# A change to a kernel

A Trainium2 kernel in raw Bass for eight cores. Each change is traced through the code before it is run; then its result is given, and at the end why.

## The inputs

From the reference program:

~~~python
D_MODEL = 1024
BATCH = 4
SEQ = 4096
DEPTH = 1
N_META = 16
CONV_WIDTH = D_MODEL
CONV_KERNEL = 31
POOL_WIDTH = D_MODEL
POOL_WINDOWS = (2, 4, 8, 16)
N_POOL_GROUPS = len(POOL_WINDOWS)
POOL_GROUP_DIM = POOL_WIDTH // N_POOL_GROUPS
N_BRANCHES = 2
D_FF = int(math.ceil(8 * D_MODEL / 3 / 256) * 256)
D_IN = 2 * CONV_WIDTH + POOL_WIDTH + N_BRANCHES * D_MODEL
RMS_EPS = 1e-6
LN_EPS = 1e-5
kernel_name = "hybrid_conv_pool_gated_encoder_block"
def setup_inputs(seed: int = 0) -> dict:
    key = jax.random.key(seed)
    ks = jax.random.split(key, 24)
    f32 = jnp.float32
    L, D = DEPTH, D_MODEL
    def nrm(k, shape, fan_in):
        return jax.random.normal(k, shape, f32) * (fan_in ** -0.5)
    def gain(k, shape):
        return 1.0 + 0.05 * jax.random.normal(k, shape, f32)
    return {
        "x": jax.random.normal(ks[0], (BATCH, SEQ, D), f32),
        "meta_tokens": jax.random.normal(ks[1], (N_META, D), f32),
        "g_mix": gain(ks[2], (L, D)),
        "w_in": nrm(ks[3], (L, D, D_IN), D),
        "b_gate": 0.02 * jax.random.normal(ks[4], (L, N_BRANCHES * D), f32),
        "w_dw": nrm(ks[5], (L, CONV_KERNEL, CONV_WIDTH), CONV_KERNEL),
        "b_dw": 0.02 * jax.random.normal(ks[6], (L, CONV_WIDTH), f32),
        "ln_g": gain(ks[7], (L, CONV_WIDTH)),
        "ln_b": 0.02 * jax.random.normal(ks[8], (L, CONV_WIDTH), f32),
        "w_conv_out": nrm(ks[9], (L, CONV_WIDTH, D), CONV_WIDTH),
        "w_pool": nrm(ks[10], (L, N_POOL_GROUPS, POOL_GROUP_DIM, POOL_GROUP_DIM), POOL_GROUP_DIM),
        "pool_scale": gain(ks[11], (L, POOL_WIDTH)),
        "w_pool_out": nrm(ks[12], (L, POOL_WIDTH, D), POOL_WIDTH),
        "w_o": nrm(ks[13], (L, D, D), D),
        "g_ffn": gain(ks[14], (L, D)),
        "w_ffn_gate": nrm(ks[15], (L, D, D_FF), D),
        "w_ffn_up": nrm(ks[16], (L, D, D_FF), D),
        "w_ffn_down": nrm(ks[17], (L, D_FF, D), D_FF),
        "g_final": gain(ks[18], (D,)),
    }
~~~

## The kernel

This version passes the check below. Parts that the changes do not touch are left out, as marked.

~~~python
import collections
import numpy as np
import concourse.bass as bass
import concourse.mybir as mybir
from concourse.bass_utils import run_bass_kernel_spmd
F32 = mybir.dt.float32
BF16 = mybir.dt.bfloat16
ALU = mybir.AluOpType
AF = mybir.ActivationFunctionType
D = 1024
KC = 8
SEQ = 4096
BATCH = 4
NMETA = 16
DFF = 2816
NFC = DFF // 128
NCORES = 8
TOK = 2048
TT = 512
NB = TOK // TT
HALO = 15
NPC = 5
PW = 416
EXT = NPC * PW
HE = EXT // 2
HP = PW // 2
NG = 16
KW = 31
WINS = (2, 4, 8, 16)
RMS_EPS = 1e-6
LN_EPS = 1e-5
NSLOT = 9
NZT = 21
PIECES = ((0, 256), (256, 256), (512, 256), (768, 416), (1184, 448), (1632, 448))
NX = len(PIECES)
RW = TOK // 2 + 12
RWP = 1040
HALVES = ((0, 1024), (1024, 1024))
S_W = 1040
FD_PARTS = ((0, 0, TT), (1, 0, TT), (2, 0, TT), (3, 0, 256), (3, 256, 256))
(PC_BGA, PC_BGB, PC_PSC, PC_GMIX, PC_GFFN, PC_GFIN) = range(0, 48, 8)
PC_BDW, PC_LNG, PC_LNB = 48, 64, 80
PC_COLS = 96
START = """q00 q01 q03 q02 a00 a01 a02 a03 S0 q11 n00 q10 n01 a10 q12 q13 a11 a12 t00 a13 t02 S1 t01 q23 n10 t03
# ... lines 45 to 48 left out
def window_steps(c):
    return max(1, WINS[c // 2].bit_length() - 1 + (WINS[c // 2] > 2))
def rix(g):
    return g % 2 + (4 if g // 2 == KC - 1 else 2 * (g // 2 % 2))
class Plan:
# ... lines 54 to 59 left out
        self.bg = collections.deque()
# ... lines 61 to 67 left out
    def put(self, *name):
        self.order.append(name)
    def pump(self, n):
        for _ in range(n):
            if self.bg:
                self.step(self.bg.popleft())
# ... lines 74 to 105 left out
    def load(self, n=1):
        for _ in range(n):
            if self.nld < len(self.weights):
                self.put("ld", self.nld)
                self.nld += 1
    def release(self, *names):
        for n in names:
            self.freed.append(n)
            self.load()
    def stage_one(self):
# ... lines 116 to 122 left out
        for t in START.split():
# ... lines 124 to 128 left out
            if k == "t":
                if p == NX - 1:
                    self.release(f"pool{i}")
                self.pump(1)
    def stage_conv(self):
        self.put("setup",)
        for c, h in [(6, 1), (7, 1)] + [(c, h) for c in range(6) for h in range(2)]:
            self.bg.extend(("w", c, h, s) for s in range(window_steps(c)))
        self.vg(0)
        self.put("im", 0)
# ... lines 139 to 143 left out
        for c in range(2, KC):
            self.vg(c)
            self.conv(c - 2)
            if c == KC - 1:
                self.pump(len(self.bg))
            self.put("im", c)
    def windows_done(self, c):
        while ("w", c, 1, window_steps(c) - 1) in self.bg:
            self.step(self.bg.popleft())
    def vg(self, c):
        for p in range(NPC):
            self.put("vg", c, p)
            if p == 2:
                self.put("ao", c, 0)
            self.pump(1)
        self.put("ao", c, 1)
        self.release(f"gate{c}", f"val{c}")
    def conv(self, c):
        self.windows_done(c)
        for g in (2 * c, 2 * c + 1):
            for h in range(2):
                self.put("cv", g, h)
            self.put("acc", g)
            self.pump(2)
            if g + 4 < NG:
                self.put("cw", g + 4)
    def ztile(self, key):
        i, by = self.zfree.popleft()
        self.z[key] = i
        self.zfrom[key] = by
        return i
    def stage_mix(self):
        self.zfree = collections.deque((i, None) for i in range(NZT))
        self.nsub = [0, 0]
        self.conv(6)
        for c in range(2):
            for b in range(NB):
                self.gate("A", c, b)
                self.pump(2)
            self.release(f"gA{c}")
        self.conv(7)
        self.pump(len(self.bg))
        for g in range(4):
            self.put("wps", g)
        self.ztile("po7")
        self.put("po7",)
        for b in range(3):
            self.gate("B", 0, b)
        for h in range(2):
            self.ztile(("mean", h))
            if h:
                self.ztile("rstd")
            self.put("lnst", h)
        self.gate("B", 0, 3)
        self.release("gB0")
        for h in range(2):
            self.put("lnr", h)
        self.bg.extend(("ln", h, g) for h in range(2) for g in range(NG))
        self.fold(0)
        self.gate("B", 1, 0)
        self.pump(2)
        self.gate("B", 1, 1)
        self.pump(2)
        self.fold(1)
        self.gate("B", 1, 2)
        self.pump(2)
        self.fold(2)
        self.gate("B", 1, 3)
        self.pump(2)
        self.release("gB1")
        self.fold(3)
        for c in range(2):
            for b in range(NB):
                self.put("P", c, b)
                self.pump(1)
        for b in range(NB):
            self.gate("A", 2, b)
            self.pump(2)
        self.merge(0, 0)
        self.pooled(2, 0)
        self.merge(0, 1)
        self.pooled(2, 1)
        self.merge(1, 0)
        self.pump(2)
        self.merge(1, 1)
        self.pooled(2, 2)
        self.pooled(2, 3)
        self.release("gA2", "gB2")
        self.pump(len(self.bg) + 4)
        self.merge(0, 2)
        self.merge(0, 3)
        self.release("co0")
        self.merge(1, 2)
        self.merge(1, 3)
        self.release("co1")
        for c in range(3, KC):
            for b in range(NB):
                self.gate("A", c, b)
                self.gate("B", c, b)
                self.put("P", c, b)
                self.merge(c - 1, b)
            self.release(f"gA{c}", f"gB{c}", f"co{c - 1}")
        self.put("xr", 0)
        for b in range(NB):
            self.merge(7, b)
        self.release("co7")
        for b in range(1, NB):
            self.put("xr", b)
    def gate(self, n, c, b):
        self.ztile((n, c, b))
        self.put(n, c, b)
    def pooled(self, c, b):
        while not self.zfree:
            self.pump(1)
        self.gate("B", c, b)
        self.put("P", c, b)
        self.pump(1)
    def merge(self, c, b):
        self.put("C", c, b)
        for n in "AB":
            self.zfree.append((self.z[n, c, b], ("C", c, b)))
    def fold(self, g):
        for ki in range(2):
            for h in range(2):
                self.put("fold", g, ki, h)
        if g < 3:
            self.release(f"wpl{g}", f"po{2 * g}", f"po{2 * g + 1}")
        else:
            self.zfree.append((self.z["po7"], ("fold", 3, 1, 1)))
            self.release("wpl3", "po6")
        self.pump(2)
# ... lines 275 to 340 left out
        self.nth = {}
        kinds = collections.Counter()
        self.tile, self.bank, self.before, self.final = {}, {}, {}, {}
# ... lines 344 to 367 left out
    def __init__(self, engine):
        self.engine = engine
        self.passed = {}
    def wait_ge(self, sem, value):
        if value > self.passed.get(id(sem), 0):
            self.passed[id(sem)] = value
            self.engine.wait_ge(sem, value)
def build_nc():
    nc = bass.Bass("TRN2", target_bir_lowering=False)
    plan = Plan()
    nth, tile, z = plan.nth, plan.tile, plan.z
    def din(name, shape, dt=F32):
        return nc.dram_tensor(name, list(shape), dt, kind="ExternalInput")
# ... lines 381 to 394 left out
    out_d = nc.dram_tensor("out", [NB, 128, KC * TT], F32, kind="ExternalOutput")
    r_d = nc.dram_tensor("rd", [2 * NB, TT], F32, kind="Internal")
    h1_d = nc.dram_tensor("h1d", [NB, 128, KC * TT], F32, kind="Internal")
    a_d = nc.dram_tensor("ad", [KC, 128, 2, HE], BF16, kind="Internal")
    top = nc.sbuf_top
    cur = [(nc.sbuf_base + 63) // 64 * 64]
    def at(name, shape, dt, off):
        t = nc.alloc_sbuf_tensor_at(name, list(shape), dt, offset=off)
        assert off + int(np.prod(shape[1:])) * mybir.dt.size(dt) <= top, (name, off, top)
        return t
    def reserve(nbytes):
        off = cur[0]
        cur[0] += (nbytes + 63) // 64 * 64
        assert cur[0] <= top, (cur[0], top)
        return off
    def alloc(name, shape, dt):
        return at(name, shape, dt, reserve(int(np.prod(shape[1:])) * mybir.dt.size(dt)))
# ... lines 412 to 416 left out
    warm = alloc("warm", [128, 1], F32)
# ... lines 418 to 430 left out
    d_sb = [at(f"d{g}", [128, 2 * TT], F32, oB + (g // 2) * EXT * 4 + (g % 2) * 4096) for g in range(NG)]
# ... lines 432 to 435 left out
    acc_s = at("acc_s", [128, TOK // 2], F32, oW)
    acc_q = at("acc_q", [128, TOK // 2], F32, oW + 4096)
# ... lines 438 to 445 left out
    dsq = [at("dsq0", [128, 2 * TT], F32, oZ + 16640), at("dsq1", [128, 2 * TT], F32, oW + 11776)]
# ... lines 447 to 449 left out
    zt = [at(f"zt{i}", [128, TT], F32, oZ + i * 2048) for i in range(NZT)]
# ... lines 451 to 459 left out
    FDB = NFC * 128 * 2
# ... lines 461 to 465 left out
    ps = [nc.alloc_psum_tensor(f"ps{i}", [128, 512], F32) for i in range(8)]
# ... lines 467 to 479 left out
    t_done = sem("t_done")
    a_sqx, a_rstd, a_psb, a_sg, a_conv, a_tanh, a_ln, a_silu, a_weff, a_sqh, a_rsh, a_gate, a_sqo, a_rso, a_take = (
        sem(f"a_{n}") for n in ("sqx", "rstd", "psb", "sg", "conv", "tanh", "ln", "silu", "weff", "sqh", "rsh", "gate",
                                "sqo", "rso", "take"))
    v_const, v_sqx, v_u, v_hb, v_win, v_a, v_acc, v_ln, v_weff, v_pool, v_merge, v_h1, v_v, v_f, v_h2, v_sumo, v_out = (
        sem(f"v_{n}") for n in ("const", "sqx", "u", "hb", "win", "a", "acc", "ln", "weff", "pool", "merge", "h1", "v",
                                "f", "h2", "sumo", "out"))
    g_sub, g_wps, g_sumh = (sem(f"g_{n}") for n in ("sub", "wps", "sumh"))
    e_rms, e_ln = eps[:, 0:1], eps[:, 1:2]
    def pcc(col, c):
        return pc[:, col + c:col + c + 1]
    def par(ap):
        return ap.rearrange("p (e x) -> p e x", e=2)
    def alt(ap):
        return ap.rearrange("p (x e) -> p e x", e=2)
    def w(name, k):
        return (po7 if name == "po7" else slot[plan.slot[name]])[:, k * 128:(k + 1) * 128]
    def wps(g, km):
        return slot[plan.slot[f"wpl{g}"]][:, km * 512:km * 512 + 256]
    def bank(key):
        if key in (("lm", 0), ("lq", 0)):
            return ps[6 if key[0] == "lm" else 7]
        return ps[plan.bank[key]]
    def normed(p, i):
        return 4 * nth["n", p, i // 4] - 3 + i % 4
    def full(p):
        return 4 * max(nth["n", p, 0], nth["n", p, 1])
    def adds_x(p, i):
        return nth["a", p, i] + sum(1 for q in (("q", 0, 2), ("q", 0, 3)) if plan.order.index(q) < plan.order.index(("a", p, i)))
    def squares_x(p, h):
        return nth["q", p, h] - sum(1 for q in (("q", 0, 2), ("q", 0, 3)) if plan.order.index(q) < plan.order.index(("q", p, h)))
    W_AT = {}
    for t in plan.order:
        if t[0] == "w":
            n = 3 if t[2] and t[3] == window_steps(t[1]) - 1 and WINS[t[1] // 2] > 2 else 1
            W_AT[t] = max(W_AT.values(), default=0) + n
    def windows(c):
        return W_AT["w", c, 1, window_steps(c) - 1]
    def ln_at(h, g):
        n = 2
        for t in plan.order:
            if t[0] == "ln":
                n += (2 if t == ("ln", 1, 0) else 0) + (1 if t[2] in far(t[1]) else 2)
                if t == ("ln", h, g):
                    return n
    def far(h):
        return [g for g in range(NG) if (g % 3 if h else g % 2)]
    LN_ALL = max(ln_at(1, g) for g in range(NG))
    def sumh(b, c):
        return 7 * b + c
    def sumo(n, c):
        return 7 * n + c
    def freed(key):
        k = key[0]
        if k == "t":
            return a_psb, nth[key]
        if k == "gt":
            return a_sg, nth[("vg",) + key[1:]]
        if k == "vl":
            return v_a, nth[("vg",) + key[1:]]
        if k == "cv":
            return a_conv, 2 * nth[key]
        if k in "AB":
            return a_tanh, TANH[key]
        if k == "P":
            return v_pool, nth[key]
        if k == "C":
            return v_merge, 2 * nth[key] - 1
        if k == "fold":
            return (v_weff, (nth[key] + 1) // 2) if key[3] else (a_weff, (nth[key] + 1) // 2)
        if k == "lm":
            return a_ln, 4
        if k == "lq":
            return v_ln, 2
        if k == "wo":
            return v_h1, nth[key]
        if k == "fg":
            return a_gate, nth[("gu",) + key[1:]]
        if k == "fu":
            return v_f, nth[("gu",) + key[1:]]
        if k == "fd":
            return v_h2, nth[key]
    TANH = {}
    for t in plan.order:
        if t[0] in "AB":
            TANH[t] = len(TANH) + 1
    def z_free(key):
        by = plan.zfrom[key]
        if by is None:
            return v_acc, 30
        if by[0] == "C":
            return v_merge, 2 * nth[by]
        if by[0] == "ln":
            return v_ln, ln_at(1, NG - 1) if by[1] else ln_at(0, NG - 1)
        if by[0] == "lncopy":
            return v_ln, ln_at(0, NG - 1) + 2
        return t_done, tile[by]
    def u_cols(b):
        x0 = (HALO + b % 2) // 2 + (b // 2) * TT
        return lambda k: uT[:, k, 1 - b % 2, x0:x0 + TT]
    def tensor(e):
        q = Queue(e)
        def empty(key):
            if plan.before[key] is not None:
                s, v = freed(plan.before[key])
                q.wait_ge(s, v)
        def loaded(name):
            if name == "po7":
                q.wait_ge(d_po7, 16)
            else:
                q.wait_ge(d_slot[plan.slot[name]], plan.loads[name])
        def chain(out, pairs):
            for i, (lhsT, rhs) in enumerate(pairs):
                m = e.matmul(out, lhsT=lhsT, rhs=rhs, start=i == 0, stop=i == len(pairs) - 1)
            m.then_inc(t_done, 1)
        def chain_of(out, pair):
            for i in range(KC):
                lhsT, rhs = pair(i)
                m = e.matmul(out, lhsT=lhsT, rhs=rhs, start=i == 0, stop=i == KC - 1)
            m.then_inc(t_done, 1)
        for t in plan.order:
# ... lines 601 to 613 left out
                def pair(i):
                    q.wait_ge(v_u, normed(p, i))
                    return w(f"pool{c}", i), uT[:, i, :, o // 2:(o + n) // 2]
                chain_of(par(bank(t)[:, 0:n]), pair)
            elif k == "vg":
# ... lines 619 to 621 left out
                for key, name in ((("gt", c, p), f"gate{c}"), (("vl", c, p), f"val{c}")):
                    loaded(name)
                    empty(key)
                    chain(par(bank(key)[:, 0:PW]), [(w(name, i), uT[:, i, :, sl]) for i in range(KC)])
            elif k == "cv":
                _, g, h = t
                q.wait_ge(d_cw[g % 4], 16 * (g // 4 + 1))
# ... lines 629 to 642 left out
            elif k == "P":
                _, c, b = t
                q.wait_ge(v_win, max(W_AT.values()))
                empty(t)
                def pair(i):
                    q.wait_ge(a_weff if c < 4 else v_weff, i + 1)
                    return weff[:, i, c * 128:(c + 1) * 128], mT[:, i, b % 2, (b // 2) * TT:(b // 2 + 1) * TT]
                chain_of(bank(t)[:], pair)
            elif k == "C":
                _, c, b = t
                loaded(f"co{c}")
                empty(t)
                def pair(i):
                    q.wait_ge(d_rg[b // 2][i], 32)
                    return w(f"co{c}", i), actT[i][b]
                chain_of(bank(t)[:], pair)
            elif k == "lnst":
                h = t[1]
                tok = slice(h * TT, (h + 1) * TT)
                q.wait_ge(d_pmask, 16)
                for key, src in ((("lm", h), acc_s), (("lq", h), acc_q)):
                    q.wait_ge(v_acc, 29 if src is acc_s else 30)
                    if h:
                        empty(key)
                    chain(bank(key)[:], [(pmask[:], src[:, tok])])
            elif k == "fold":
                _, g, ki, h = t
                loaded(f"po{2 * g}")
                loaded(f"po{2 * g + 1}")
                q.wait_ge(g_wps, 2 * (g + 1))
                empty(t)
                po = [po7 if (g, km) == (3, 1) else slot[plan.slot[f"po{2 * g + km}"]] for km in range(2)]
                chain(bank(t)[:], [(wps(g, km)[:, ki * 128:(ki + 1) * 128], po[km][:, h * 512:(h + 1) * 512])
                                   for km in range(2)])
            elif k == "wo":
                _, b, c = t
                loaded(f"wo{c}")
                empty(t)
                def pair(i):
                    q.wait_ge(v_merge, 2 * nth["C", i, b])
                    return w(f"wo{c}", i), mrg[i][b]
                chain_of(bank(t)[:], pair)
            elif k == "rs":
                n = t[1]
                q.wait_ge(g_sumh, sumh(n, 7))
                q.wait_ge(v_ln, LN_ALL)
                q.wait_ge(a_rsh, max(2 * n - 1, 0))
                chain(ps[6][:], [(ones[:], ac1[n % 2][:])])
            elif k == "gu":
                _, j, b = t
                tok = slice(b * TT, (b + 1) * TT)
                for key, name in ((("fg", j, b), f"fg{j}"), (("fu", j, b), f"fu{j}")):
                    loaded(name)
                    empty(key)
                    def pair(i):
                        q.wait_ge(v_v, KC * b + i + 1)
                        return w(name, i), vT[:, i, tok]
                    chain_of(bank(key)[:], pair)
            elif k == "fd":
# ... lines 702 to 707 left out
            elif k == "sp":
                n = t[1]
                m = FD_PARTS[n][2]
                if n < 4:
                    q.wait_ge(v_sumo, sumo(n, 7))
                    q.wait_ge(a_rso, max(2 * n - 1, 0))
                    for j in range(4):
                        i = e.matmul(ps[6][32 * j:32 * j + 32, 0:m // 4], lhsT=ones[:, 0:32],
# ... lines 716 to 725 left out
    def scalar(e):
        q = Queue(e)
        def act(out, in_, func, bias=None, scale=1.0):
            if bias is None:
                return e.activation(out=out, in_=in_, func=func, scale=scale)
            return e.activation(out=out, in_=in_, func=func, scale=scale, bias=bias)
        q.wait_ge(v_const, 3)
        act(warm[:], e_rms, AF.Ln, bias=e_rms)
        for t in plan.order:
            k = t[0]
            if k == "q":
                _, p, h = t
                if p > 0 or h < 2:
                    o, n = PIECES[p]
                    q.wait_ge(d_x[p], 16)
                    act(sqx[:, 2 * h:2 * h + 2, o:o + n], xb[p][:, 2 * h:2 * h + 2, :], AF.Square).then_inc(a_sqx, 1)
            elif k == "S":
                p = t[1]
                st = ps[6][:, 0:PIECES[p][1]]
                q.wait_ge(t_done, tile[t])
                act(st, st, AF.Ln, bias=e_rms).then_inc(a_rstd, 1)
                q.wait_ge(a_rstd, 2 * p + 1)
                if p > 0:
                    q.wait_ge(v_u, full(p - 1))
                act(ps[7][:, 0:PIECES[p][1]], st, AF.Exp, scale=-0.5).then_inc(a_rstd, 1)
            elif k == "t":
                _, p, c = t
                o, n = PIECES[p]
                q.wait_ge(t_done, tile[t])
                act(alt(psb[c][:, o:o + n]), par(bank(t)[:, 0:n]), AF.Copy).then_inc(a_psb, 1)
            elif k == "vg":
                _, c, p = t
                key = ("gt", c, p)
                q.wait_ge(t_done, tile[key])
                q.wait_ge(v_a, max(nth[t] - (2 if p else 1), 0))
                act(sg[p % 2][:], bank(key)[:, 0:PW], AF.Sigmoid).then_inc(a_sg, 1)
            elif k == "cv":
                _, g, h = t
                tok = slice(h * TT, (h + 1) * TT)
                bd = pc[:, PC_BDW + g:PC_BDW + g + 1]
                q.wait_ge(t_done, tile[t])
                q.wait_ge(v_win, windows(g // 2))
                act(d_sb[g][:, tok], bank(t)[:], AF.Identity, bias=bd).then_inc(a_conv, 1)
                if g > 1:
                    q.wait_ge(v_acc, 2 * (g - 2))
                act((acc_q if g == 0 else dsq[g % 2])[:, tok], bank(t)[:], AF.Square, bias=bd).then_inc(a_conv, 1)
            elif k in "AB":
                _, c, b = t
                q.wait_ge(t_done, tile[t])
                q.wait_ge(v_hb, 1)
                if plan.zfrom[t] is not None or z[t] >= 8:
                    q.wait_ge(*z_free(t))
                col = c + (KC if k == "B" else 0)
                act(zt[z[t]][:], bank(t)[:], AF.Tanh, bias=hb[:, col:col + 1], scale=0.5).then_inc(a_tanh, 1)
            elif k == "fold":
                _, g, ki, h = t
                if h == 0:
                    q.wait_ge(t_done, max(tile[t], tile["lq", 1]))
                    q.wait_ge(a_ln, 8)
                    act(weff[:, 2 * g + ki, 0:512], bank(t)[:], AF.Copy).then_inc(a_weff, 1)
            elif k == "lnst":
                h = t[1]
                tok = slice(h * TT, (h + 1) * TT)
                q.wait_ge(t_done, tile["lq", h])
                act(acc_q[:, tok], bank(("lm", h))[:], AF.Square).then_inc(a_ln, 1)
                act(zt[z["mean", h]][:], bank(("lm", h))[:], AF.Copy).then_inc(a_ln, 1)
            elif k == "lnr":
                h = t[1]
                tok = slice(h * TT, (h + 1) * TT)
                q.wait_ge(v_ln, h + 1)
                act(acc_q[:, tok], acc_q[:, tok], AF.Ln, bias=e_ln).then_inc(a_ln, 1)
                q.wait_ge(a_ln, 5 + 2 * h)
                act(zt[z["rstd"]][:] if h else ps[7][:], acc_q[:, tok], AF.Exp, scale=-0.5).then_inc(a_ln, 1)
            elif k == "si":
                _, h, c = t
                q.wait_ge(v_ln, ln_at(h, 2 * c + 1))
                for g in (2 * c, 2 * c + 1):
                    act(actX[g][h], d_sb[g][:, h * TT:(h + 1) * TT], AF.Silu, bias=pc[:, PC_LNB + g:PC_LNB + g + 1],
                        scale=pc[:, PC_LNG + g:PC_LNG + g + 1]).then_inc(a_silu, 1)
            elif k == "wo":
                _, b, c = t
                q.wait_ge(v_h1, nth[t])
                if c == 0:
                    if b > 1:
                        q.wait_ge(t_done, tile["rs", b - 2])
                    out = ac1[b % 2]
                else:
                    if c > 3:
                        q.wait_ge(g_sumh, sumh(b, c - 3))
                    elif b > 0:
                        q.wait_ge(g_sumh, sumh(b - 1, {1: 7, 2: 5, 3: 6}[c]))
                    out = sq1[c % 3]
                act(out[:], h1b[b][:, c, :], AF.Square).then_inc(a_sqh, 1)
            elif k == "rs":
                n = t[1]
                q.wait_ge(t_done, tile[t])
                q.wait_ge(g_sumh, sumh(min(n + 1, NB - 1), 6))
                act(sq1[0][:], ps[6][:], AF.Ln, bias=e_rms).then_inc(a_rsh, 1)
                q.wait_ge(a_rsh, 2 * n + 1)
                if n > 0:
                    q.wait_ge(v_v, KC * n)
                act(ps[7][:], sq1[0][:], AF.Exp, scale=-0.5).then_inc(a_rsh, 1)
            elif k == "gu":
                _, j, b = t
                key = ("fg", j, b)
                q.wait_ge(t_done, tile[key])
                if nth[t] > 3:
                    q.wait_ge(v_f, nth[t] - 3)
                act(sgf[(nth[t] - 1) % 3][:], bank(key)[:], AF.Silu).then_inc(a_gate, 1)
            elif k == "fd":
                _, n, c = t
# ... lines 837 to 842 left out
                else:
# ... lines 844 to 847 left out
                    out = sq1[c % 3]
                act(out[:, 0:m], h2b[b % 3][:, c, o:o + m], AF.Square).then_inc(a_sqo, 1)
            elif k == "sp":
                n = t[1]
                m = FD_PARTS[n][2]
                q.wait_ge(t_done, tile[t])
                if n < 4:
                    if n > 0:
                        q.wait_ge(d_r[0], 16 * n)
                    act(rq[0][:, 0:m // 4], ps[6][:, 0:m // 4], AF.Ln, bias=e_rms).then_inc(a_rso, 1)
                    q.wait_ge(a_rso, 2 * n + 1)
                    act(rq[1][:, 0:m // 4], rq[0][:, 0:m // 4], AF.Exp, scale=-0.5).then_inc(a_rso, 1)
                else:
                    q.wait_ge(v_sumo, sumo(n, 6))
                    act(sq1[0][:, 0:m], ps[6][:, 0:m], AF.Ln, bias=e_rms).then_inc(a_rso, 1)
                    q.wait_ge(a_rso, 2 * n + 1)
                    q.wait_ge(v_out, KC * n)
                    act(ps[7][:, 0:m], sq1[0][:, 0:m], AF.Exp, scale=-0.5).then_inc(a_take, 1)
            elif k == "on":
                n = t[1]
                if n < 4:
                    m = FD_PARTS[n][2]
                    q.wait_ge(d_r[1], 16 * (n + 1))
                    if n > 0:
                        q.wait_ge(v_out, KC * n)
                    act(ps[7][:, 0:m], rb[:, 0:m], AF.Copy).then_inc(a_take, 1)
    def vector(e):
        q = Queue(e)
        def tt(out, a, b, op):
            return e.tensor_tensor(out=out, in0=a, in1=b, op=op)
        def stt(out, a, s, b, op0, op1):
            return e.scalar_tensor_tensor(out=out, in0=a, scalar=s, in1=b, op0=op0, op1=op1)
# ... lines 880 to 882 left out
        done = collections.Counter()
        used = [0, 0]
        def window(c, half, s):
# ... lines 886 to 893 left out
            if wd == 2:
                tt(m, alt(psb[c][:, lo:lo + n]), own, ALU.subtract).then_inc(v_win, 1)
                done["win"] += 1
                return
# ... lines 898 to 901 left out
            if s < window_steps(c) - 1:
                width -= 1 << s
                q.wait_ge(v_win, max(used[s % 2], done["win"] if s else 0))
                used[(s + 1) % 2] = done["win"] + 1
                tt(s12[s % 2][:, 0:width], src[:, 0:width], src[:, 1 << s:(1 << s) + width], ALU.add).then_inc(v_win, 1)
                done["win"] += 1
                return
            q.wait_ge(v_win, done["win"])
            stt(m, alt(src), 1.0 / wd, own, ALU.mult, ALU.subtract).then_inc(v_win, 1)
            done["win"] += 1
            used[(s + 1) % 2] = done["win"] + half
            if half:
                tt(tmp8[:], src[:, n - 8:n], invc[:, g * 8:(g + 1) * 8], ALU.mult).then_inc(v_win, 1)
                q.wait_ge(v_win, done["win"] + 1)
                tt(mT[:, c, :, TOK // 2 - 4:TOK // 2], alt(tmp8[:]), alt(psb[c][:, HALO + TOK - 8:HALO + TOK]),
                   ALU.subtract).then_inc(v_win, 1)
                done["win"] += 2
        for t in plan.order:
            k = t[0]
            if k == "q":
                _, p, h = t
                if p == 0 and h >= 2:
                    o, n = PIECES[p]
                    x = xb[p][:, 2 * h:2 * h + 2, :]
                    q.wait_ge(d_x[p], 16)
                    tt(sqx[:, 2 * h:2 * h + 2, o:o + n], x, x, ALU.mult).then_inc(v_sqx, 1)
            elif k == "a":
                _, p, i = t
# ... lines 930 to 937 left out
                elif i == 2:
                    q.wait_ge(v_sqx, max(adds_x(p, 0), adds_x(p, 1)))
                else:
                    q.wait_ge(v_sqx, adds_x(p, 2))
                out = sqx[:, a:a + m, o:o + n]
                tt(out, out, sqx[:, b:b + m, o:o + n], ALU.add).then_inc(v_sqx, 1)
            elif k == "n":
                _, p, h = t
# ... lines 946 to 948 left out
                for i in range(4 * h, 4 * h + 4):
                    stt(uT[:, i, :, o // 2:(o + n) // 2], par(xb[p][:, i, :]), pcc(PC_GMIX, i), par(ps[7][:, 0:n]),
                        ALU.mult, ALU.mult).then_inc(v_u, 1)
            elif k == "w":
                if t[2]:
                    q.wait_ge(d_invc, 16)
                window(*t[1:])
            elif k == "setup":
                e.tensor_scalar(out=hb[:], in0=pc[:, PC_BGA:PC_BGA + 16], scalar1=0.5, scalar2=None,
                                op0=ALU.mult).then_inc(v_hb, 1)
            elif k == "vg":
                _, c, p = t
                sl = slice(p * HP, (p + 1) * HP)
                q.wait_ge(t_done, tile["vl", c, p])
                q.wait_ge(a_sg, nth[t])
                if c > 1:
                    q.wait_ge(d_ad[2 * (c % 2) + (p > 2)], 16 * (c // 2))
                tt(aT[c % 2][:, :, sl], par(bank(("vl", c, p))[:, 0:PW]), par(sg[p % 2][:]), ALU.mult).then_inc(v_a, 1)
            elif k == "acc":
                g = t[1]
                if g > 0:
                    q.wait_ge(a_conv, 2 * nth["cv", g, 1])
                    q.wait_ge(v_acc, max(2 * (g - 1) - 1, 0))
                    tt(acc_s[:], d_sb[0][:] if g == 1 else acc_s[:], d_sb[g][:], ALU.add).then_inc(v_acc, 1)
                    q.wait_ge(v_acc, 2 * (g - 1))
                    tt(acc_q[:], acc_q[:], dsq[g % 2][:], ALU.add).then_inc(v_acc, 1)
            elif k == "lnst":
                h = t[1]
                tok = slice(h * TT, (h + 1) * TT)
                q.wait_ge(t_done, tile["lq", h])
                q.wait_ge(a_ln, 2 * h + 1)
                tt(acc_q[:, tok], bank(("lq", h))[:], acc_q[:, tok], ALU.subtract).then_inc(v_ln, 1)
                done["ln"] += 1
            elif k == "ln":
                _, h, g = t
                if h == 1 and g == 0:
                    q.wait_ge(a_ln, 8)
                    q.wait_ge(v_ln, done["ln"])
                    e.tensor_copy(out=ps[6][:], in_=zt[z["mean", 1]][:]).then_inc(v_ln, 1)
                    e.tensor_copy(out=ps[7][:], in_=zt[z["rstd"]][:]).then_inc(v_ln, 1)
                    done["ln"] += 2
                    q.wait_ge(v_ln, done["ln"])
                d = d_sb[g][:, h * TT:(h + 1) * TT]
                if g in far(h):
                    q.wait_ge(g_sub, nth["sub", h, g])
                else:
                    tt(d, d, ps[6][:], ALU.subtract).then_inc(v_ln, 1)
                    done["ln"] += 1
                    q.wait_ge(v_ln, done["ln"])
                q.wait_ge(a_ln, 6 + 2 * h)
                tt(d, d, ps[7][:], ALU.mult).then_inc(v_ln, 1)
                done["ln"] += 1
            elif k == "fold":
                _, g, ki, h = t
                if h:
                    q.wait_ge(t_done, max(tile[t], tile["lq", 1]))
                    if g == 1:
                        q.wait_ge(a_ln, 8)
                    e.tensor_copy(out=weff[:, 2 * g + ki, 512:1024], in_=bank(t)[:]).then_inc(v_weff, 1)
            elif k == "P":
                _, c, b = t
                zb = zt[z["B", c, b]][:]
                q.wait_ge(t_done, tile[t])
                q.wait_ge(a_tanh, TANH["B", c, b])
                stt(zb, zb, 1.0, bank(t)[:], ALU.add, ALU.mult).then_inc(v_pool, 1)
            elif k == "C":
                _, c, b = t
                za, zb = zt[z["A", c, b]][:], zt[z["B", c, b]][:]
                q.wait_ge(t_done, tile[t])
                q.wait_ge(a_tanh, TANH["A", c, b])
                stt(za, za, 1.0, bank(t)[:], ALU.add, ALU.mult).then_inc(v_merge, 1)
                q.wait_ge(v_pool, nth["P", c, b])
                q.wait_ge(v_merge, 2 * nth[t] - 1)
                tt(mrg[c][b], za, zb, ALU.add).then_inc(v_merge, 1)
            elif k == "wo":
                _, b, c = t
                h = h1b[b][:, c, :]
                q.wait_ge(t_done, tile[t])
                q.wait_ge(d_xr[b], 16)
                stt(h, bank(t)[:], 0.5, h, ALU.mult, ALU.add).then_inc(v_h1, 1)
            elif k == "vn":
                _, b, c = t
                q.wait_ge(a_rsh, 2 * (b + 1))
                q.wait_ge(v_h1, nth["wo", b, c])
                stt(vT[:, c, b * TT:(b + 1) * TT], h1b[b][:, c, :], pcc(PC_GFFN, c), ps[7][:], ALU.mult,
                    ALU.mult).then_inc(v_v, 1)
            elif k == "gu":
# ... lines 1036 to 1039 left out
                if j < 12:
                    q.wait_ge(d_h1[(0, 1, 3)[j // 4]], 16)
                tt(fT[j][:, b * TT:(b + 1) * TT], bank(key)[:], sgf[(nth[t] - 1) % 3][:], ALU.mult).then_inc(v_f, 1)
            elif k == "fd":
                _, n, c = t
# ... lines 1045 to 1047 left out
                q.wait_ge(d_h2[b % 3], 16 * (b // 3 + 1))
                tt(x, bank(t)[:, 0:m], x, ALU.add).then_inc(v_h2, 1)
                if c > 0 and (n, c) != (4, KC - 1):
                    a = ac1[n % 2][:, 0:m]
                    q.wait_ge(a_sqo, nth[t])
                    q.wait_ge(v_sumo, sumo(n, c - 1))
                    tt(a, a, sq1[c % 3][:, 0:m], ALU.add).then_inc(v_sumo, 1)
            elif k == "on":
                n = t[1]
# ... lines 1057 to 1059 left out
                for c in range(KC):
                    x = h2b[b % 3][:, c, o:o + m]
                    stt(x, x, pcc(PC_GFIN, c), ps[7][:, 0:m], ALU.mult, ALU.mult).then_inc(v_out, 1)
    def gpsimd(e):
        q = Queue(e)
# ... lines 1065 to 1073 left out
        for t in plan.order:
# ... lines 1075 to 1088 left out
            elif k == "ao":
                _, c, h = t
                sl = slice(3 * HP, HE) if h else slice(0, 3 * HP)
                i = 2 * (c % 2) + h
                q.wait_ge(v_a, nth["vg", c, 4 if h else 2])
                q.wait_ge(d_ad[i], 16 * (c // 2))
                e.dma_start(out=a_d.ap()[c][:, :, sl], in_=aT[c % 2][:, :, sl]).then_inc(d_ad[i], 16)
            elif k == "cw":
                g = t[1]
                if g < 4:
                    q.wait_ge(v_u, KC * NX)
                else:
                    q.wait_ge(t_done, tile["cv", g - 4, 1])
                    q.wait_ge(d_cw[g % 4], 16 * (g // 4))
                e.dma_start(out=cw[g % 4][:].rearrange("p j q m -> p (j q m)"), in_=cw_d.ap()[g]).then_inc(d_cw[g % 4], 16)
            elif k == "wps":
                g = t[1]
                q.wait_ge(d_slot[plan.slot[f"wpl{g}"]], plan.loads[f"wpl{g}"])
                for km in range(2):
                    src = slotf[plan.slot[f"wpl{g}"]][:, km * 256:(km + 1) * 256]
                    e.tensor_scalar(out=wps(g, km), in0=src, scalar1=pcc(PC_PSC, 2 * g + km),
                                    scalar2=0.5 if WINS[g] == 2 else None, op0=ALU.mult,
                                    **({"op1": ALU.mult} if WINS[g] == 2 else {})).then_inc(g_wps, 1)
            elif k == "po7":
                q.wait_ge(v_acc, 30)
                e.dma_start(out=po7[:], in_=w_po.ap()[7]).then_inc(d_po7, 16)
            elif k == "sub":
                _, h, g = t
                d = d_sb[g][:, h * TT:(h + 1) * TT]
                q.wait_ge(a_ln, 2 * h + 2)
                e.tensor_tensor(out=d, in0=d, in1=zt[z["mean", h]][:], op=ALU.subtract).then_inc(g_sub, 1)
            elif k == "xr":
                b = t[1]
                if b == 0:
                    q.wait_ge(t_done, tile["P", 7, 3])
                    e.dma_start(out=h1b[0][:].rearrange("p k t -> p (k t)"), in_=xr_d.ap()[0]).then_inc(d_xr[0], 16)
            elif k == "wo":
                _, b, c = t
                if c > 0:
                    a = ac1[b % 2][:]
                    q.wait_ge(a_sqh, nth[t])
                    q.wait_ge(g_sumh, sumh(b, c - 1))
                    e.tensor_tensor(out=a, in0=a, in1=sq1[c % 3][:], op=ALU.add).then_inc(g_sumh, 1)
            elif k == "wfd":
                c = t[1]
                q.wait_ge(t_done, tile["wo", NB - 1, KC - 1])
                if c > 3:
                    q.wait_ge(d_h1[2], 16)
                e.dma_start(out=wfd[c][:].rearrange("p j m -> p (j m)"), in_=w_fd.ap()[c]).then_inc(d_fd[c], 16)
    def sync(e):
# ... lines 1139 to 1142 left out
        for t in plan.order:
# ... lines 1144 to 1147 left out
            elif k == "im":
# ... lines 1149 to 1151 left out
                if c == 1:
                    q.wait_ge(v_win, max(windows(6), windows(7)))
                elif c == KC - 1:
                    q.wait_ge(v_win, max(W_AT.values()))
                    for h in range(2):
                        q.wait_ge(d_ad[h], 16 * 4)
                for g in (2 * c, 2 * c + 1):
                    if 1 < c < KC - 1:
                        q.wait_ge(t_done, tile["cv", g - 4, 1])
                        q.wait_ge(d_rep[rix(g)], 128 * (c // 2))
                    for j in range(4):
                        for r in range(2):
                            src = bass.AP(a_d, (128 * c + 64 * (g % 2) + 16 * j) * EXT + HE * r, [[EXT, 16], [1, 4], [1, RW]])
                            e.dma_start(out=rep[rix(g)][r::2, j, 0:RW], in_=src).then_inc(d_rep[rix(g)], 16)
            elif k == "si":
                _, h, c = t
# ... lines 1168 to 1222 left out
def _cols(wm, n):
    k = wm.shape[0] // 128
    return np.ascontiguousarray(wm.reshape(k, 128, n, 128).transpose(2, 1, 0, 3)).reshape(n, 128, k * 128)
def _host_inputs(inputs):
# ... lines 1227 to 1229 left out
    def arr(name):
        return np.asarray(inputs[name], f32)[0]
    def fm(v):
        return np.asarray(v, f32).reshape(KC, 128).T
    pc = np.zeros((128, PC_COLS), f32)
    bg = arr("b_gate")
# ... lines 1236 to 1250 left out
    T = SEQ + NMETA
# ... lines 1252 to 1265 left out
    for core in range(NCORES):
# ... lines 1267 to 1292 left out
def _gather(results, core):
    o = np.asarray(results[core]["out"]).reshape(2, 2, 128, KC, TT)
    return o.transpose(0, 4, 1, 3, 2).reshape(TOK, D)
_NC_CACHE = {}
def kernel(**inputs):
    maps = _host_inputs(inputs)
    if "nc" not in _NC_CACHE:
        _NC_CACHE["nc"] = build_nc()
    nc = _NC_CACHE["nc"]
    res = run_bass_kernel_spmd(nc, maps, core_ids=list(range(NCORES)))
    out = np.empty((BATCH, SEQ, D), np.float32)
    for core in range(NCORES):
        b, half = core // 2, core % 2
        out[b, half * TOK:(half + 1) * TOK] = _gather(res.results, core)
    return out
~~~

## The check

Each version is built for the chip and then run in the instruction-level simulator with its race detector on. The run must end, and the outputs must be finite and agree with the reference within bounds. A version can fail by a data race, a semaphore race, a deadlock, NaN or inf, wrong values, a read of memory that it has not written, or a refusal by the build. The simulator fills memory that was never written with NaN and refuses most reads of bytes that still belong to an earlier tile.

## Change 1, to the kernel above

~~~diff
--- before.py
+++ after.py
@@ -164,7 +164,7 @@
             for h in range(2):
                 self.put("cv", g, h)
             self.put("acc", g)
-            self.pump(2)
+            self.pump(1)
             if g + 4 < NG:
                 self.put("cw", g + 4)
     def ztile(self, key):
@@ -187,31 +187,28 @@
             self.put("wps", g)
         self.ztile("po7")
         self.put("po7",)
-        for b in range(3):
+        for b in range(2):
             self.gate("B", 0, b)
         for h in range(2):
             self.ztile(("mean", h))
             if h:
                 self.ztile("rstd")
             self.put("lnst", h)
-        self.gate("B", 0, 3)
+        self.put("lnr",)
+        self.bg.extend(("ln", h, g) for h in range(2) for g in range(NG))
+        for b in (2, 3):
+            self.gate("B", 0, b)
+            self.pump(2)
         self.release("gB0")
-        for h in range(2):
-            self.put("lnr", h)
-        self.bg.extend(("ln", h, g) for h in range(2) for g in range(NG))
         self.fold(0)
         self.gate("B", 1, 0)
         self.pump(2)
-        self.gate("B", 1, 1)
-        self.pump(2)
-        self.fold(1)
-        self.gate("B", 1, 2)
-        self.pump(2)
-        self.fold(2)
-        self.gate("B", 1, 3)
-        self.pump(2)
-        self.release("gB1")
-        self.fold(3)
+        for g in (1, 2, 3):
+            self.gate("B", 1, g)
+            if g == 3:
+                self.release("gB1")
+            self.fold(g)
+            self.pump(1)
         for c in range(2):
             for b in range(NB):
                 self.put("P", c, b)
@@ -516,7 +513,7 @@
     def windows(c):
         return W_AT["w", c, 1, window_steps(c) - 1]
     def ln_at(h, g):
-        n = 2
+        n = 4
         for t in plan.order:
             if t[0] == "ln":
                 n += (2 if t == ("ln", 1, 0) else 0) + (1 if t[2] in far(t[1]) else 2)
@@ -529,6 +526,9 @@
         return 7 * b + c
     def sumo(n, c):
         return 7 * n + c
+    def acc_at(g, h, s):
+        return 2 * g - 1 + s if g < NG - 2 else 2 * (NG - 3) + 4 * (g - NG + 2) + 2 * h + s + 1
+    ACC_ALL = acc_at(NG - 1, 1, 1)
     def freed(key):
         k = key[0]
         if k == "t":
@@ -547,10 +547,8 @@
             return v_merge, 2 * nth[key] - 1
         if k == "fold":
             return (v_weff, (nth[key] + 1) // 2) if key[3] else (a_weff, (nth[key] + 1) // 2)
-        if k == "lm":
-            return a_ln, 4
-        if k == "lq":
-            return v_ln, 2
+        if k in ("lm", "lq"):
+            return v_ln, 4
         if k == "wo":
             return v_h1, nth[key]
         if k == "fg":
@@ -566,7 +564,7 @@
     def z_free(key):
         by = plan.zfrom[key]
         if by is None:
-            return v_acc, 30
+            return v_acc, ACC_ALL
         if by[0] == "C":
             return v_merge, 2 * nth[by]
         if by[0] == "ln":
@@ -660,8 +658,8 @@
                 h = t[1]
                 tok = slice(h * TT, (h + 1) * TT)
                 q.wait_ge(d_pmask, 16)
-                for key, src in ((("lm", h), acc_s), (("lq", h), acc_q)):
-                    q.wait_ge(v_acc, 29 if src is acc_s else 30)
+                for s, (key, src) in enumerate(((("lm", h), acc_s), (("lq", h), acc_q))):
+                    q.wait_ge(v_acc, acc_at(NG - 1, h, s))
                     if h:
                         empty(key)
                     chain(bank(key)[:], [(pmask[:], src[:, tok])])
@@ -781,21 +779,22 @@
                 _, g, ki, h = t
                 if h == 0:
                     q.wait_ge(t_done, max(tile[t], tile["lq", 1]))
-                    q.wait_ge(a_ln, 8)
+                    q.wait_ge(a_ln, 5)
                     act(weff[:, 2 * g + ki, 0:512], bank(t)[:], AF.Copy).then_inc(a_weff, 1)
             elif k == "lnst":
                 h = t[1]
                 tok = slice(h * TT, (h + 1) * TT)
+                if h == 0:
+                    act(warm[:], e_rms, AF.Ln, bias=e_rms)
                 q.wait_ge(t_done, tile["lq", h])
                 act(acc_q[:, tok], bank(("lm", h))[:], AF.Square).then_inc(a_ln, 1)
-                act(zt[z["mean", h]][:], bank(("lm", h))[:], AF.Copy).then_inc(a_ln, 1)
             elif k == "lnr":
-                h = t[1]
-                tok = slice(h * TT, (h + 1) * TT)
-                q.wait_ge(v_ln, h + 1)
-                act(acc_q[:, tok], acc_q[:, tok], AF.Ln, bias=e_ln).then_inc(a_ln, 1)
-                q.wait_ge(a_ln, 5 + 2 * h)
-                act(zt[z["rstd"]][:] if h else ps[7][:], acc_q[:, tok], AF.Exp, scale=-0.5).then_inc(a_ln, 1)
+                q.wait_ge(v_ln, 4)
+                act(acc_q[:], acc_q[:], AF.Ln, bias=e_ln).then_inc(a_ln, 1)
+                q.wait_ge(a_ln, 3)
+                for h in range(2):
+                    act(zt[z["rstd"]][:] if h else ps[7][:], acc_q[:, h * TT:(h + 1) * TT], AF.Exp,
+                        scale=-0.5).then_inc(a_ln, 1)
             elif k == "si":
                 _, h, c = t
                 q.wait_ge(v_ln, ln_at(h, 2 * c + 1))
@@ -966,23 +965,29 @@
                 tt(aT[c % 2][:, :, sl], par(bank(("vl", c, p))[:, 0:PW]), par(sg[p % 2][:]), ALU.mult).then_inc(v_a, 1)
             elif k == "acc":
                 g = t[1]
-                if g > 0:
-                    q.wait_ge(a_conv, 2 * nth["cv", g, 1])
-                    q.wait_ge(v_acc, max(2 * (g - 1) - 1, 0))
-                    tt(acc_s[:], d_sb[0][:] if g == 1 else acc_s[:], d_sb[g][:], ALU.add).then_inc(v_acc, 1)
-                    q.wait_ge(v_acc, 2 * (g - 1))
-                    tt(acc_q[:], acc_q[:], dsq[g % 2][:], ALU.add).then_inc(v_acc, 1)
+                parts = [(0, slice(0, TT)), (1, slice(TT, 2 * TT))] if g > NG - 3 else [(1, slice(0, 2 * TT))]
+                for h, tok in parts if g > 0 else []:
+                    q.wait_ge(a_conv, 2 * nth["cv", g, h])
+                    if g > 1:
+                        q.wait_ge(v_acc, acc_at(g - 1, h, 0))
+                    tt(acc_s[:, tok], (d_sb[0] if g == 1 else acc_s)[:, tok], d_sb[g][:, tok], ALU.add).then_inc(v_acc, 1)
+                    if g > 1:
+                        q.wait_ge(v_acc, acc_at(g - 1, h, 1))
+                    tt(acc_q[:, tok], acc_q[:, tok], dsq[g % 2][:, tok], ALU.add).then_inc(v_acc, 1)
             elif k == "lnst":
                 h = t[1]
-                tok = slice(h * TT, (h + 1) * TT)
-                q.wait_ge(t_done, tile["lq", h])
-                q.wait_ge(a_ln, 2 * h + 1)
-                tt(acc_q[:, tok], bank(("lq", h))[:], acc_q[:, tok], ALU.subtract).then_inc(v_ln, 1)
-                done["ln"] += 1
+                q.wait_ge(t_done, tile["lm", h])
+                e.tensor_copy(out=zt[z["mean", h]][:], in_=bank(("lm", h))[:]).then_inc(v_ln, 1)
+                for i in range(2) if h else ():
+                    tok = slice(i * TT, (i + 1) * TT)
+                    q.wait_ge(t_done, tile["lq", i])
+                    q.wait_ge(a_ln, i + 1)
+                    tt(acc_q[:, tok], bank(("lq", i))[:], acc_q[:, tok], ALU.subtract).then_inc(v_ln, 1)
+                done["ln"] += 1 + 2 * h
             elif k == "ln":
                 _, h, g = t
                 if h == 1 and g == 0:
-                    q.wait_ge(a_ln, 8)
+                    q.wait_ge(a_ln, 5)
                     q.wait_ge(v_ln, done["ln"])
                     e.tensor_copy(out=ps[6][:], in_=zt[z["mean", 1]][:]).then_inc(v_ln, 1)
                     e.tensor_copy(out=ps[7][:], in_=zt[z["rstd"]][:]).then_inc(v_ln, 1)
@@ -995,7 +1000,7 @@
                     tt(d, d, ps[6][:], ALU.subtract).then_inc(v_ln, 1)
                     done["ln"] += 1
                     q.wait_ge(v_ln, done["ln"])
-                q.wait_ge(a_ln, 6 + 2 * h)
+                q.wait_ge(a_ln, 4 + h)
                 tt(d, d, ps[7][:], ALU.mult).then_inc(v_ln, 1)
                 done["ln"] += 1
             elif k == "fold":
@@ -1003,7 +1008,7 @@
                 if h:
                     q.wait_ge(t_done, max(tile[t], tile["lq", 1]))
                     if g == 1:
-                        q.wait_ge(a_ln, 8)
+                        q.wait_ge(a_ln, 5)
                     e.tensor_copy(out=weff[:, 2 * g + ki, 512:1024], in_=bank(t)[:]).then_inc(v_weff, 1)
             elif k == "P":
                 _, c, b = t
@@ -1110,12 +1115,12 @@
                                     scalar2=0.5 if WINS[g] == 2 else None, op0=ALU.mult,
                                     **({"op1": ALU.mult} if WINS[g] == 2 else {})).then_inc(g_wps, 1)
             elif k == "po7":
-                q.wait_ge(v_acc, 30)
+                q.wait_ge(v_acc, ACC_ALL)
                 e.dma_start(out=po7[:], in_=w_po.ap()[7]).then_inc(d_po7, 16)
             elif k == "sub":
                 _, h, g = t
                 d = d_sb[g][:, h * TT:(h + 1) * TT]
-                q.wait_ge(a_ln, 2 * h + 2)
+                q.wait_ge(v_ln, 1 if h == 0 else 2)
                 e.tensor_tensor(out=d, in0=d, in1=zt[z["mean", h]][:], op=ALU.subtract).then_inc(g_sub, 1)
             elif k == "xr":
                 b = t[1]
~~~

### Trace

1. The hunks in order.
 - `conv`: pump 2 becomes 1, so window steps spread differently.
 - `stage_mix`: two B gates instead of three before `lnst`; one `("lnr",)`; `ln` items queued earlier; the fold loop re-rolled.
 - `ln_at`: base 2 becomes 4.
 - New `acc_at` and `ACC_ALL` number `v_acc`.
 - `freed`: `lm` and `lq` both become `v_ln` 4. `z_free`: `ACC_ALL`.
 - Tensor `lnst`: waits per half. Scalar fold: `a_ln` 8 becomes 5.
 - Scalar `lnst`: a `warm` Ln is added and the mean copy is gone. `lnr`: one Ln over 1024 columns, then two Exps.
 - Vector `acc`: g = 14 and 15 are split by half. Vector `lnst`: writes `zt[z["mean", h]]` and does both subtractions at h = 1. Vector `ln` and fold: new `a_ln` values.
 - GpSimd: `po7` waits `ACC_ALL`; `sub` waits `v_ln` 1 or 2.

2. Window pumping. Could `im` or `cv` wait for a window that now comes too late? `vg(0)`, `vg(1)` and `vg(2)` pump five each before the first `conv`, and chunks 6 and 7 need 5 + 5 = 10 steps at the head of the deque. `conv(c)` still calls `self.windows_done(c)` first, and `if c == KC - 1: self.pump(len(self.bg))` precedes `im 7`. `W_AT` is computed from the plan, so the numbers follow.

3. `v_acc` numbering. g=1 gives 1, 2. g=13 gives 25, 26. g=14 gives 26+1+2h+s: 27, 28, then 29, 30. g=15 gives 31, 32, 33, 34. Vector issues s=0 then s=1 per half: g=1..13 give 26 increments, g=14 and 15 give four each, total 34 = `ACC_ALL`. For g=14, h=0 the waits are 25 and 26; for g=15 they are 27, 28, 29, 30, each naming the writer of the slice read. At g=1 the `a_conv` wait for `("cv", 1, 1)` covers `d_sb[0]` and the g=0 squares in `acc_q`.

4. Reuse of `dsq`. Scalar still waits `q.wait_ge(v_acc, 2 * (g - 2))`. For g=15 that is 26, the g=13 add that read `dsq[1]`. For g=14 it is 24, the g=12 add. Both lie below the split, so the old formula still names the right increment.

5. Tensor `lnst`. lm0 waits 31, lq0 32, lm1 33, lq1 34; each names the last add into the half read. Scalar then squares into `acc_q[:, tok]` after `tile["lq", h]`, so half 0 is overwritten only after lq0 read it, while lq1 reads the other columns.

6. `v_ln` and `a_ln`. Vector: mean0 is 1, mean1 is 2, subtractions 3 and 4; `done["ln"] += 1 + 2 * h` gives 1 + 3 = 4, the new base. Scalar: Squares 1 and 2, Ln 3, Exps 4 and 5. Vector waits `a_ln` 1 and 2 before the subtractions; `lnr` waits `v_ln` 4 before the in-place Ln, then 3 before the Exps; `ln` waits 4+h before using `ps[7]`. Exp h=0 writes `ps[7]`, which held lq0; the subtraction reading lq0 is increment 3, covered by 4.

7. Does `freed` at `v_ln` 4 cover scalar's read of lm1? The fourth increment follows vector's wait on `a_ln` 2, which is that Square. It also covers vector's copy at 2 and lq1.

8. `sub` formerly waited on scalar's mean; now on `v_ln` 1 or 2, which vector's mean copies give. It overwrites `d_sb[g]` half h. Copy 0 follows `tile["lm", 0]`, hence `v_acc` 31, the last `acc_s` read of half 0; copy 1 implies 33. For g up to 13 the full-width reads ended by 25.

9. Mean tiles. Indices: A takes 0-7, po7 8, B 9-10, mean0 11, mean1 12, rstd 13. `zt[11]` starts at oZ+22528, beyond `dsq0`, which ends at oZ+20736. Vector passed `a_conv` for the last cv before this write, and `tile["lm", 0]` follows every cv matmul on the tensor queue. Other buffers in that area are in lines left out.

10. Does `zfree` run dry? B fills 14-19, leaving tile 20. Before A(2,0) the pumps total 2+2 at the late B0 gates, 2 for fold 0, 2 after B(1,0), 9 in the loop and 8 in the P loop: 25. The printed `z_free` names tags `ln` and `lncopy`; the code releasing them sits in the left-out `step`. The former order had pumped 24 there, so this is at least as advanced. po7's tile returns in `fold(3)`.

11. Deadlock. Scalar runs B00, B01, lnst 0 and 1, lnr. Lnr needs `v_ln` 4, hence lq1 and `a_ln` 2, both ahead of it. Vector's `ln` needs `a_ln` 4 or 5 and `g_sub`; GpSimd's `sub` needs only `v_ln` 1 or 2. Folds need `a_ln` 5, already issued. No cycle among the printed lines.

12. The added `act(warm[:], e_rms, AF.Ln, bias=e_rms)` rewrites `warm` on the same engine. The Trainium skill's PSUM page calls the ScalarE queue strict FIFO, and many later scalar increments, waited for by other engines and fed back, separate the two writes. Nothing printed reads `warm`.

13. The mean copy changed engine. Scalar Square reads `bank(("lm", h))` after `tile["lq", h]`; vector's `tensor_copy` reads the same bank after `tile["lm", h]`. Does anything order these two reads? No semaphore is printed between them. The Trainium skill's PSUM page warns that ScalarE and VectorE reads overlapping in one bank and quadrant raise a collision on silicon, reads against reads included. This is a real hazard there. Values are not in conflict, since neither writes.

14. How likely is the overlap? The copy may begin once lm is done, while the Square must also await lq, an fp32 chain of 512 columns. By the vector cost row the copy takes about (120+512)/0.96, near 660 ns. Vector is otherwise idle by then, since two B gates separate the last cv from lm0. The copy tends to run under the lq matmul, but order is not guaranteed. Whether the detector counts two unordered reads of one bank as a conflict is not shown.

15. (1,0) copies into `ps[6]` after `a_ln` 5, hence after scalar's lm0 read. Fold g=1 writes `weff` after `a_ln` 5, the last `a_ln` increment. These waits keep their old meaning.

16. Weighing. Counts, ownership and order close everywhere except the pair of reads in step 13. The riskiest new access is vector's read of the lm bank beside scalar's Square; for data, `return v_ln, 4` together with the `a_ln` wait closes its reuse, but bank exclusivity between the two reads stays open. Since it is read against read and staggered by the lq chain, the forecast is that the version passes, with a bank conflict as the main alternative.

Verdict before the run: it passes the check (chance of passing: 66 in 100).

### Result

The version failed with a data race.

~~~text
PsumBankConflict: PSUM bank conflict (core 0): Activation READ(ps6) and the earlier DVE READ(ps6) both use PSUM bank 6, partitions 0-31, and nothing orders them: the earlier instruction is DVE instruction #217 and engine Activation is only synchronized with DVE instructions through #216.
Prior Instruction I-7759 : DVE TensorCopy out=[dt.float32@zt11_142_set:[[512, 128], [1, 512]]] in=[dt.float32@ps6_set:[[512, 128], [1, 512]]]  update:S[v_ln]++1
Current Instruction I-6607 : ACT Activation out=[dt.float32@acc_q_104_set:[[1024, 128], [1, 512]]] in=[dt.float32@ps6_set:[[512, 128], [1, 512]], 0, 1, 0] func=ActivationFunctionType.Square  update:S[a_ln]++1
~~~

## Trying a fix

Step 13 found this fault: DVE instruction #217, the mean copy into zt11, and the Activation Square both read ps6, with no semaphore between them. The Square must wait for the copy's `v_ln` increment. The half 1 pair has the same gap, so the wait takes `h + 1`.

~~~diff
--- before.py
+++ after.py
@@ -788,4 +788,5 @@
                     act(warm[:], e_rms, AF.Ln, bias=e_rms)
                 q.wait_ge(t_done, tile["lq", h])
+                q.wait_ge(v_ln, h + 1)
                 act(acc_q[:, tok], bank(("lm", h))[:], AF.Square).then_inc(a_ln, 1)
             elif k == "lnr":
~~~

Vector's mean copies give `v_ln` 1 and 2, so each Square follows the copy that reads its bank. Neither copy waits for `a_ln`; the first such wait follows copy 1, so no cycle arises, unless the left-out bank plan puts lm1 behind a release at `v_ln` 4. No count changes. A second fault, hidden because the run stopped at the first Square, is the main risk, above all in the changed `ln` and tile order. Chance of passing: 86 in 100.

The patched version passed the check.

The run bears out the added wait: Scalar's Squares now follow Vector's mean copies, and the check passes. The patch cures the fault at both halves and gives up any overlap of each copy with its Square; the rest of the change stays. The forecast's doubt about lm1's bank rested on left-out lines, and the run ended without that deadlock. Only the simulator ran the patched version, not a chip.

## Why change 1 failed

The Trainium skill's PSUM page decides the case: two engines that access one bank and quadrant at the same time collide, read with read included, and here nothing kept Vector's new copy and Scalar's Square apart. Before the change Scalar made both `lnst` reads of the `lm` bank, and Vector's later `ln` reads of `ps[6]` at h = 0 followed its wait on `a_ln` 3. A chip would raise `PSUM_COLLISION` and may return wrong data whenever the two overlap; this overlap was not run on a chip.

The trace in hindsight. Step 13 found the pair and the missing semaphore, and cited the rule. Steps 14 and 16 then threw the finding away. Step 14 says "Whether the detector counts two unordered reads of one bank as a conflict is not shown", and step 16 relies on "read against read and staggered by the lq chain". The stagger was an unproved timing estimate: the copy's 660 ns was never compared with a figure for the lq chain, and no duration replaces a wait in a check for ordering. The cited page lists ScalarE-read with VectorE-read among the colliding pairs, which settles the hazard for a chip; that the check counts such a pair too was shown by the run.

Step 13's "Values are not in conflict" does not fit that page, where colliding readers mostly get wrong data. The recounts of `ACC_ALL` 34, `v_ln` 1 to 4, `a_ln` 1 to 5, mean 0 in tile 11 and 25 pumps against 24 hold.

To carry over. When a change moves one of several reads of a PSUM bank to another engine, look for a wait, or a chain of waits, that orders it against every access of another engine to the same bank and quadrant, reads included; an estimate that the two will not overlap does not close the question.
